# A change to a kernel

A Trainium2 kernel in raw Bass. Each change is traced through the code before it is run; then its result is given, and at the end why.

## The inputs

From the reference program:

~~~python
D_MODEL = 1024
BATCH = 1
SEQ = 256
DEPTH = 2
GRID_W = 64
CTX_LEN = 256
RET_HEADS = 4
RET_QK_HEAD = 128
RET_V_HEAD = 256
RET_QK_WIDTH = RET_HEADS * RET_QK_HEAD
RET_V_WIDTH = RET_HEADS * RET_V_HEAD
CONV_WIDTH = 1024
CONV_TAPS = 3
D_FF = 2816
CHUNK = 128
N_MOD = 9
ROPE_BASE = 10000.0
NORM_EPS = 1e-6
IN_SECTIONS = (RET_QK_WIDTH, RET_V_WIDTH, RET_QK_WIDTH, RET_V_WIDTH, CONV_WIDTH, CONV_WIDTH, CONV_WIDTH, D_MODEL, D_MODEL)
IN_WIDTH = 2 * RET_QK_WIDTH + 2 * RET_V_WIDTH + 3 * CONV_WIDTH + 2 * D_MODEL
KV_WIDTH = RET_QK_WIDTH + RET_V_WIDTH
kernel_name = "hybrid_retention_shortconv_macaron_dit"
_drawn_inputs = setup_inputs
def setup_inputs(seed: int = 0) -> dict:
    key = jax.random.key(seed)
    ks = jax.random.split(key, 20)
    def nrm(k, shape, scale=1.0):
        return jax.random.normal(k, shape, jnp.float32) * scale
    base_decay = jnp.log1p(-jnp.power(2.0, -5.0 - jnp.arange(RET_HEADS, dtype=jnp.float32)))
    return {
        "x": nrm(ks[0], (BATCH, SEQ, D_MODEL)),
        "c": nrm(ks[1], (BATCH, D_MODEL)),
        "ctx": nrm(ks[2], (BATCH, CTX_LEN, D_MODEL)),
        "c_ctx": nrm(ks[3], (D_MODEL,)),
        "norm_w": 1.0 + nrm(ks[4], (DEPTH, 3, D_MODEL), 0.05),
        "w_mod": nrm(ks[5], (DEPTH, D_MODEL, N_MOD * D_MODEL), 0.3 * D_MODEL ** -0.5),
        "b_mod": nrm(ks[6], (DEPTH, N_MOD * D_MODEL), 0.02),
        "ffn1_w_up": nrm(ks[7], (DEPTH, D_MODEL, 2 * D_FF), D_MODEL ** -0.5),
        "ffn1_w_down": nrm(ks[8], (DEPTH, D_FF, D_MODEL), D_FF ** -0.5),
        "w_in": nrm(ks[9], (DEPTH, D_MODEL, IN_WIDTH), D_MODEL ** -0.5),
        "ret_log_decay": base_decay[None, None, :] * (1.0 + nrm(ks[10], (DEPTH, 2, RET_HEADS), 0.05)),
        "conv_w": nrm(ks[11], (DEPTH, CONV_TAPS, CONV_WIDTH), CONV_TAPS ** -0.5),
        "w_ret_out": nrm(ks[12], (DEPTH, RET_V_WIDTH, D_MODEL), RET_V_WIDTH ** -0.5),
        "w_conv_out": nrm(ks[13], (DEPTH, CONV_WIDTH, D_MODEL), CONV_WIDTH ** -0.5),
        "w_out": nrm(ks[14], (DEPTH, D_MODEL, D_MODEL), D_MODEL ** -0.5),
        "ffn2_w_up": nrm(ks[15], (DEPTH, D_MODEL, 2 * D_FF), D_MODEL ** -0.5),
        "ffn2_w_down": nrm(ks[16], (DEPTH, D_FF, D_MODEL), D_FF ** -0.5),
        "final_norm_w": 1.0 + nrm(ks[17], (D_MODEL,), 0.05),
    }
def setup_inputs(seed=0):
    import zlib
    import numpy as np
    out = dict(_drawn_inputs(seed))
    spreads = {}
    factors = {'c_ctx': 3.007, 'norm_w': 2.982}
    for name, (base, spread) in spreads.items():
        noise = np.random.default_rng([zlib.crc32(name.encode()), seed]).standard_normal(out[name].shape)
        drawn = base * np.exp(spread * noise) if base else spread * noise
        out[name] = __import__('jax').numpy.asarray(drawn.astype(out[name].dtype))
    for name, factor in factors.items():
        out[name] = (out[name] * factor).astype(out[name].dtype)
    return out
~~~

## The kernel

This version passes the check below. Parts that the changes do not touch are left out, as marked.

~~~python
import math
from contextlib import ExitStack
import numpy as np
import concourse.bass as bass
from concourse import mybir
F32 = mybir.dt.float32
F32R = mybir.dt.float32r
ACT = mybir.ActivationFunctionType
ALU = mybir.AluOpType
AXX = mybir.AxisListType.X
P = 128
D = 1024
# ... lines 13 to 15 left out
DEPTH = 2
HEADS, DK, DV = 4, 128, 256
FF = 2816
# ... lines 19 to 22 left out
UW = 1024
SLOTS = 6
LEAD = 3
SECTIONS = 9
# ... lines 27 to 58 left out
HALF = 256
# ... lines 60 to 64 left out
        self.bank, self.use = bank, use
class Stage:
    def __init__(self, kind, layer, T, which=0):
        self.kind, self.layer, self.T, self.which = kind, layer, T, which
# ... lines 69 to 101 left out
def plan():
    p = Plan()
    def stage(kind, layer, T, units, operands=0, which=0):
        s = Stage(kind, layer, T, which)
        s.u, s.n, s.o = p.u, units, p.o
        s.pr, s.gt, s.hc, s.mix, s.score, s.ov, s.on, s.hh = p.pr, p.gt, p.hc, p.mix, p.score, p.ov, p.on, p.hh
# ... lines 108 to 122 left out
    for layer in range(DEPTH):
        last = layer == DEPTH - 1
# ... lines 125 to 161 left out
        after = p.stages[at + 1] if at + 1 < len(p.stages) else None
# ... lines 163 to 169 left out
        elif s.kind in ("up", "k"):
# ... lines 171 to 221 left out
        elif s.kind in ("conv", "gates"):
# ... lines 223 to 234 left out
        elif s.kind in ("down", "out"):
# ... lines 236 to 283 left out
def build(nc, x, c, ctx_in, c_ctx, norm_w, w_mod, b_mod, up1, down1, w_in, log_decay, conv_w,
# ... lines 285 to 296 left out
    XN = place("XN", [P, KT, 2, 512], F32, cursor[0])
    Y = place("Y", [P, KT, 2, 512], F32R)
# ... lines 299 to 321 left out
    XROWS = place("XROWS", [P, 4, D], F32, zone + 65536)
# ... lines 323 to 327 left out
    SQOUT = [place(f"SQOUT{t}", [P, D], F32, zone + 90112 + 4096 * t) for t in range(2)]
# ... lines 329 to 332 left out
    RAWP, LOP, HIP = [[place(f"{n}{i}", [P, KT, 2 * P], dt, cursor[0] + 4 * UW * (SLOTS * m + 2 * i)) for i in range(2)]
# ... lines 334 to 336 left out
    TMP = place("TMP", [P, 4, 512])
# ... lines 338 to 349 left out
    MODS = place("MODS", [P, DEPTH * SECTIONS, 2, KT])
    AMUL = place("AMUL", [P, 2, KT])
    GATE = place("GATE", [P, 2, KT])
    SC = place("SC", [P, 2, KT])
    SS4 = place("SS4", [P, 4])
    LG = place("LG", [P, DEPTH * 2 * HEADS])
# ... lines 356 to 360 left out
    with es:
        B = [es.enter_context(nc.psum_tensor(f"bank{i}", [P, 512], F32)) for i in range(8)]
        def sem(name):
            return es.enter_context(nc.semaphore(name))
        raw_landed = [sem(f"raw_landed{s}") for s in range(SLOTS + 5)]
        mod_landed = [sem(f"mod_landed{s}") for s in range(2)]
        drained = [sem(f"drained{b}") for b in range(8)]
        wm_landed = [sem(f"wm_landed{b}") for b in range(16)]
        c_landed, vec_landed, keep_landed, lg_landed, mixc_landed = (
            sem("c_landed"), sem("vec_landed"), sem("keep_landed"), sem("lg_landed"), sem("mixc_landed"))
        x_landed = [sem("x_landed"), sem("ctx_landed")]
        gate_done, half_copied, taken = sem("gate_done"), sem("half_copied"), sem("taken")
        gates_set, gate_rows, final_landed = sem("gates_set"), sem("gate_rows"), sem("final_landed")
        ht_turned, row_done, xrow_done, xsq_done, ssb_done = (
            sem("ht_turned"), sem("row_done"), sem("xrow_done"), sem("xsq_done"), sem("ssb_done"))
        xroot_done, xinv_done, xn_left, xn_right, xn_turned, scaled, dense = (
            sem("xroot_done"), sem("xinv_done"), sem("xn_left"), sem("xn_right"), sem("xn_turned"), sem("scaled"),
            sem("dense"))
        hi_done, lo_done, unit_done, half_done, tail_added, high_added = (
            sem("hi_done"), sem("lo_done"), sem("unit_done"), sem("half_done"), sem("tail_added"), sem("high_added"))
        prod_done, ophi_done, oplo_done, mix_done = (
            sem("prod_done"), sem("ophi_done"), sem("oplo_done"), sem("mix_done"))
        sq_done, sqsum_done, ss_done, rb_done = (
            sem("sq_done"), sem("sqsum_done"), sem("ss_done"), sem("rb_done"))
        y_done, yhi_done, ylo_done, amul_done, gate_set = (
            sem("y_done"), sem("yhi_done"), sem("ylo_done"), sem("amul_done"), sem("gate_set"))
        rot_landed = [sem("k_swapped"), sem("q_swapped")]
        rope_part, rope_done = sem("rope_part"), sem("rope_done")
        kq_hi, kq_lo = sem("kq_hi"), sem("kq_lo")
        v_hi, v_lo, p_hi, p_lo = sem("v_hi"), sem("v_lo"), sem("p_hi"), sem("p_lo")
        exp_done, dec_part, dec_done = sem("exp_done"), sem("dec_part"), sem("dec_done")
        score_done, ov_done, osq_done, osum_done, on_done = (
            sem("score_done"), sem("ov_done"), sem("osq_done"), sem("osum_done"), sem("on_done"))
        hss_done, hrb_done = sem("hss_done"), sem("hrb_done")
        half_row_done, half_scaled, half_base_done = (
            sem("half_row_done"), sem("half_scaled"), sem("half_base_done"))
        mod_step, mod_fin, mod_spread, mods_ready = (
            sem("mod_step"), sem("mod_fin"), sem("mod_spread"), sem("mods_ready"))
        mod_summed = sem("mod_summed")
        small_set, vec_turned, x_turned = (
            sem("small_set"), sem("vec_turned"), sem("x_turned"))
        c_turned, sc_wide, wm_used, cols_done, mods0_done = (
            sem("c_turned"), sem("sc_wide"), sem("wm_used"), sem("cols_done"), sem("mods0_done"))
        x_summed, ctx_summed, x_rooted, x_inverse, diag_done, rb0_done = (
# ... lines 405 to 414 stand in the diff
        last_u = pl.u
        def spare(tensor, j, n):
            return tensor[:, j:j + n, :, HALF:2 * HALF]
        def strip(slot, raw=False):
            home = (S if raw else Z) if slot < SLOTS + 4 else (XN if raw else Y)
# ... lines 420 to 449 left out
        TCOLS = (slice(0, P), slice(P, 2 * P))
        HCOLS = (slice(0, HALF), slice(HALF, 2 * HALF))
# ... lines 452 to 474 left out
        def _(sp):
            def load(u, src):
                slot = pl.slot[u]
                if u in pl.spreads:
                    sp.wait_ge(mod_fin, 8 * (pl.spreads[u] - 1))
                    for j in range(1, 4):
                        for q in range(4):
                            sp.dma_start(MRQ[32 * q:32 * q + 32, j, :], MRQ[32 * (q ^ j):32 * (q ^ j) + 32, 0, :]
                                         ).then_inc(mod_spread, 16)
                if pl.prior[u] is not None:
                    sp.wait_ge(unit_done, pl.prior[u] + 1)
# ... lines 486 to 488 left out
                else:
                    dst = dst.rearrange("p c a n -> p (c a) n")
                    if src.shape[1] == KT:
                        for e in range(2):
                            sp.dma_start(dst[:, :, e * P:(e + 1) * P], src.rearrange("p (b e) n -> p b e n", e=2)[:, :, e, :]
# ... lines 494 to 496 left out
                sp.dma_start(dst, src).then_inc(raw_landed[slot], 16)
# ... lines 498 to 500 left out
            for t, src in enumerate((x[0], ctx_in[0])):
                sp.dma_start(XROWS[:, 2 * t:2 * t + 2, :], src.rearrange("(t p) d -> p t d", p=P)
                             ).then_inc(x_landed[t], 16)
                if t == 0:
                    sp.dma_start(CK[:], keep_in).then_inc(keep_landed, 16)
            for s in stages:
                if s.kind == "ada":
                    up_s, wu = follows(s), UP[0][0]
                    def load_mod(b):
                        g, sec, k0 = b // 4, 1 - b % 4 // 2, 4 * (b % 2)
# ... lines 511 to 525 stand in the diff
                        load(s.u + cc, block_of(w, 0, KT, (cc // 2) * P + (cc % 2) * FF))
                elif s.rows:
                    w = (w_out[s.layer] if s.kind == "out" else DOWN[s.which][s.layer])
                    for cc in range(s.n):
                        load(s.u + cc, w.rearrange("(k p) n -> p k n", p=P)[:, cc:cc + 1, :])
                elif s.kind == "down":
                    w = DOWN[s.which][s.layer]
# ... lines 533 to 535 left out
                elif s.kind in ("k", "q", "g", "out", "conv", "gates"):
# ... lines 537 to 541 left out
                    if s.kind == "conv":
                        r = stages[stages.index(s) - 2]
                        sp.wait_ge(ov_done, r.ov + r.nO * HEADS)
                    for cc in range(s.n):
                        if s.wide and s.kind == "conv" and cc == 12:
                            sp.wait_ge(gates_set, 2)
                            sp.wait_ge(ov_done, pl.ov)
                            for i in range(2):
                                sp.dma_start(MODACC[0:1, i, :], MR[:, KT * i:KT * i + KT]).then_inc(gate_rows, 16)
                            sp.dma_start(final_row, final_w.partition_broadcast(P).rearrange("p (j n) -> p j n", n=HALF)
                                         ).then_inc(final_landed, 16)
                        if s.wide and s.kind == "gates" and cc < 7:
                            sp.wait_ge(gate_rows, 32 + 16 * cc)
                            n = 2 ** cc
                            sp.dma_start(MODACC[n:2 * n, :, :], MODACC[0:n, :, :]).then_inc(gate_rows, 16)
# ... lines 557 to 563 left out
                elif s.kind == "final":
                    for t in range(2):
                        sp.wait_ge(left_done, t + 1)
                        sp.dma_start(out[0, t * P:(t + 1) * P, 0:512], TMP[:, 2 * t, :]).then_inc(out_stored, 16)
                    sp.wait_ge(out_stored, 64)
        @block.tensor
        def _(pe):
# ... lines 571 to 576 left out
            def wide_unit(u, bank, X, cols, operands):
                pe.wait_ge(hi_done, u + 1)
# ... lines 579 to 582 left out
                pe.wait_ge(lo_done, u + 1)
# ... lines 584 to 586 left out
            def unit(s, cc, acc, X, k0=0, nk=KT, first=True, end=True, operands=None):
# ... lines 588 to 592 left out
                pe.wait_ge(lo_done, u + 1)
# ... lines 594 to 621 left out
            def first_four(s, after_out, between):
                for cc in range(3):
                    bank_wait(pe, s.acc[cc])
                pe.wait_ge(lo_done, s.u + 3)
                for h, cols in enumerate(HCOLS):
# ... lines 627 to 633 left out
                    if h == 0:
                        bank_wait(pe, s.acc[3])
                        pe.wait_ge(lo_done, s.u + 4)
# ... lines 637 to 642 left out
            def last_half(s, tail, X, h, cols):
                acc = s.half_acc[h][0]
                bank_wait(pe, acc)
                for part, u in enumerate(tail):
                    nk = min(KT, JF - KT * part)
                    pe.wait_ge(hi_done, u + 1)
# ... lines 649 to 651 left out
                    pe.wait_ge(lo_done, u + 1)
# ... lines 653 to 685 left out
            def row_stage(s, X, operands, between=None):
                last = s.n - 5
                for k in range(last):
                    pe.wait_ge(lo_done, s.u + k + 1)
# ... lines 690 to 695 left out
                for i in range(4):
# ... lines 697 to 699 left out
                    for k in range(last, s.n):
                        if i == 0:
                            pe.wait_ge(lo_done, s.u + k + 1)
# ... lines 703 to 718 left out
            def row_units(s, t, between=None):
                if t == 0:
                    for cc in range(4):
                        bank_wait(pe, s.acc[cc])
                        pe.wait_ge(lo_done, s.u + cc + 1)
# ... lines 724 to 740 left out
            def keep_clock(n, bank=6):
                for _ in range(n):
                    mm(B[bank][:, 0:P], ONES[:], ONES[:], start=True, stop=True)
            def sumsq(s, h):
                bank_wait(pe, follows(s).ss_acc[h])
                pe.wait_ge(sqsum_done, last_add(s, h))
                cols = HCOLS[h]
                mm(B[4][:, 0:HALF], ONES[:], SQACC[:, cols], start=True, stop=True).then_inc(ss_done, 1)
            pe.wait_ge(small_set, 1)
            keep_clock(16, 3)
# ... lines 751 to 754 left out
            keep_clock(6, 3)
            for s in stages:
                T = s.T
                if s.kind == "ada":
                    up_s = follows(s)
                    def modulation(b):
                        g, sec = b // 4, 1 - b % 4 // 2
                        acc = s.rows[g]
                        if b % 4 == 0:
                            bank_wait(pe, acc)
                        pe.wait_ge(wm_landed[b], 16)
                        for kk in range(4):
                            ins = mm(B[acc.bank][32 * kk:32 * kk + 32, 0:GROUP], SCW[:, 4 * (b % 2) + kk, sec, :],
                                     WM[b][:, kk, :], start=(b % 4 == 0), stop=(b % 4 == 3),
                                     tile_position=(0, 32 * kk))
                        ins.then_inc(wm_used, 1)
                    def columns(g):
                        acc = s.cols_acc[g]
                        bank_wait(pe, acc)
                        drain_wait(pe, s.rows[g])
                        for m in range(2):
# ... lines 776 to 793 stand in the diff
                        for cc in units:
# ... lines 795 to 802 stand in the diff
                    for half in range(2):
                        pe.wait_ge(x_landed[half], 16)
                        for k in range(KT):
                            if half == 0:
                                bank_wait(pe, s.turn[k])
                            for t in range(2 * half, 2 * half + 2):
                                ins = nc.tensor.transpose(B[s.turn[k].bank][:, t * P:(t + 1) * P],
                                                          XROWS[:, t, k * P:(k + 1) * P], ident)
                            if half == 1:
                                ins.then_inc(x_turned, 1)
                    bank_wait(pe, s.vec_acc)
                    pe.wait_ge(vec_landed, 16 * 5)
                    for g in range(2):
# ... lines 816 to 830 stand in the diff
                    keep_clock(6, s.turn[7].bank)
# ... lines 832 to 839 stand in the diff
                        columns(g + 1)
                        high_low(2 * g + 1, four)
                        low_high(2 * g + 1, four)
                    high_high(KT - 2, four)
                    high_low(KT - 2, four)
                    low_high(KT - 2, four)
                    for cc in range(4):
                        high_high(KT - 1, (cc,))
                        high_low(KT - 1, (cc,))
                        low_high(KT - 1, (cc,))
                elif s.kind in ("up", "k"):
# ... lines 851 to 858 left out
                    for cc in range(4, s.n):
                        unit(s, cc, s.acc[cc], Y)
                elif s.kind == "q":
                    for cc in range(4):
                        unit(s, cc, s.acc[cc], Y)
                elif s.kind == "v":
                    for cc in range(8):
                        half, kp = cc // 4, cc % 4
                        u = s.u + cc
                        pe.wait_ge(lo_done, u + 1)
                        for kk in range(2):
                            k = 2 * kp + kk
                            for tt in range(4):
                                if k == 0:
                                    bank_wait(pe, s.acc[4 * half + tt])
                                for a, w in ((0, 0), (0, 1), (1, 0)):
                                    ins = mm(B[s.acc[4 * half + tt].bank][:], Y[:, k, a, tt * P:(tt + 1) * P],
# ... lines 876 to 967 left out
                elif s.kind in ("down", "out"):
# ... lines 969 to 980 left out
                    for h, cols in enumerate(HCOLS):
                        for i, u in enumerate(tail):
# ... lines 983 to 987 left out
                            if h == 0:
                                pe.wait_ge(lo_done, u + 1)
# ... lines 990 to 999 left out
        def _(act):
            A = nc.scalar.activation
            split_at = [0]
            def split_upto(u):
                while split_at[0] <= min(u, last_u - 1):
# ... lines 1005 to 1007 left out
                    A(weights(v, 0), raw_weights(v), ACT.Copy).then_inc(hi_done, 1)
# ... lines 1009 to 1019 left out
            def square(s, n, h, acc):
# ... lines 1021 to 1031 left out
                else:
                    if n > 2:
                        act.wait_ge(sqsum_done, s.add[n - 2, None])
                    dst = TMP[:, n % 2, cols]
                A(dst, H[:, n, cols], ACT.Square).then_inc(sq_done, 1)
# ... lines 1037 to 1040 left out
            def y_hi(s, h, ks):
                cols = HCOLS[h]
                which = 2 * s.which if s.kind == "up" else 1
                shift = MODS[:, SECTIONS * s.layer + 3 * which, h, :]
                for k in ks:
                    act.wait_ge(y_done, KT * s.halves[h] + k + 1)
                    A(Y[:, k, 0, cols], TMP[:, k % 4, cols], ACT.Identity, bias=shift[:, k:k + 1]).then_inc(yhi_done, 1)
# ... lines 1048 to 1050 left out
            def first_upper(s, cc, dst):
                act.wait_ge(left_units, 3 * s.border + cc + 1)
                A(dst[:, HCOLS[0]], B[s.acc[cc].bank][:, HALF:2 * HALF], ACT.Copy).then_inc(first_copied, 1)
                act.wait_ge(unit_done, s.u + cc + 1)
                A(dst[:, HCOLS[1]], B[s.second[cc].bank][:, HALF:2 * HALF], ACT.Copy).then_inc(first_copied, 1)
# ... lines 1056 to 1061 left out
            def row_square(r, t, c):
# ... lines 1063 to 1066 left out
                A(halves2(CV[:]), xrow(t, c), ACT.Square, accum_out=SS4[:, 2 * t + c:2 * t + c + 1]).then_inc(xsq_done, 1)
            def row_base(r, t):
                act.wait_ge(xsq_done, 4 * r + 2 * t + 1)
                A(SSB[:, t:t + 1], SS4[:, 2 * t:2 * t + 1], ACT.Identity, bias=EPST[:, 0:1], scale=1.0 / D).then_inc(ssb_done, 1)
            def row_root(r, t):
                act.wait_ge(xsq_done, 4 * r + 2 * t + 2)
                act.wait_ge(ssb_done, 2 * r + t + 1)
                A(RT4[:, t:t + 1], SS4[:, 2 * t + 1:2 * t + 2], ACT.Sqrt, bias=SSB[:, t:t + 1], scale=1.0 / D
# ... lines 1075 to 1080 left out
            def y_rows(s, t, ks):
                for k in ks:
                    act.wait_ge(y_done, KT * s.halves[t] + k + 1)
                    A(Y[:, k, 0, TCOLS[t]], TMP[:, k % 4, 0:P], ACT.Copy).then_inc(yhi_done, 1)
# ... lines 1085 to 1103 left out
                act.dma_start(CROWS[r:r + KT, :], src.rearrange("(r p) -> r p", p=P)).then_inc(c_landed, 16)
            for g, parts in enumerate((
                    ((b_mod[0], 0), (norm_w.rearrange("l i d -> (l i d)"), 72), (final_w, 120)),
                    ((b_mod[1], 0), (conv_w.rearrange("l i d -> (l i d)"), 72)))):
# ... lines 1108 to 1126 stand in the diff
                    def rows_out(g):
                        acc = s.rows[g]
                        act.wait_ge(wm_used, 4 * g + 4)
# ... lines 1130 to 1140 stand in the diff
                    def y0(*ks):
# ... lines 1142 to 1163 stand in the diff
                    if s.joint:
                        A(RT4[:, 3:4], EPST[:, 0:1], ACT.Silu)
                        split_upto(s.u + 4)
# ... lines 1167 to 1172 stand in the diff
                            upper_half(s, cc, TMP[:, o % 2, HALF:2 * HALF])
                            if j > 0:
                                operand_hi(s, o - 1, Z, product=s.pr + j)
                            drain_wait(act, s.acc[cc])
# ... lines 1177 to 1224 left out
                elif s.rows:
# ... lines 1226 to 1228 left out
                    for t in range(2):
# ... lines 1230 to 1234 left out
                        else:
                            for e in range(2):
                                act.wait_ge(xrow_done, 8 + e)
                                act.wait_ge(xsq_done, 7 + e)
                                A(CV[:, 0:HALF], xrow(1, 1)[:, e, :], ACT.Square, accum_out=SSQ[:, e:e + 1]).then_inc(xsq_done, 1)
# ... lines 1240 to 1295 left out
                elif s.kind == "v":
                    act.wait_ge(mixc_landed, 16 * (s.layer + 1))
                    act.wait_ge(lg_landed, 16)
# ... lines 1299 to 1465 left out
        def _(dve):
# ... lines 1467 to 1531 left out
            def norm_scale(s):
                which = 2 * s.which if s.kind == "up" else 1
# ... lines 1534 to 1545 left out
            def norm(s, h, before=None):
                which = 2 * s.which if s.kind == "up" else 1
                shift = section(s.layer, 3 * which)
                cols, y = HCOLS[h], KT * s.halves[h]
                def y_lo(k):
                    dve.wait_ge(yhi_done, y + k + 1)
                    V_.scalar_tensor_tensor(Y[:, k, 1, cols], TMP[:, k % 4, cols], shift[:, h, k:k + 1],
                                            Y[:, k, 0, cols].bitcast(F32), ALU.add, ALU.subtract).then_inc(ylo_done, 1)
                for k in range(KT):
                    if k >= 4:
                        dve.wait_ge(ylo_done, y + k - 3)
                    V_.scalar_tensor_tensor(TMP[:, k % 4, cols], H[:, k, cols], AMUL[:, h, k:k + 1], RB[:, cols],
                                            ALU.mult, ALU.mult).then_inc(y_done, 1)
# ... lines 1559 to 1568 left out
            def set_gate(s):
# ... lines 1570 to 1572 left out
                V_.tensor_scalar(GATE[:], section(s.layer, sec), factor, None, ALU.mult).then_inc(gate_set, 1)
# ... lines 1574 to 1603 left out
            def row_residual(s, r, t, c):
# ... lines 1605 to 1610 left out
                V_.tensor_tensor(part, halves2(B[acc.bank][:]), gate_row(r, c), ALU.mult).then_inc(drained[acc.bank], 1)
                drain_wait(dve, acc)
                V_.tensor_tensor(xrow(t, c), part, xrow(t, c), ALU.add).then_inc(xrow_done, 1)
            def last_residual(s, e):
                part, x = PARTS[:, 1, :, HALF:2 * HALF], xrow(1, 1)
                if e == 0:
                    dve.wait_ge(half_row_done, 1)
                    V_.tensor_tensor(part, halves2(B[s.acc[3].bank][:]), gate_row(1, 1), ALU.mult).then_inc(half_scaled, 1)
                    dve.wait_ge(half_scaled, 1)
                    V_.tensor_tensor(x, part, x, ALU.add).then_inc(xrow_done, 1)
                else:
# ... lines 1622 to 1626 left out
                    V_.tensor_tensor(x[:, 1, :], part[:, 1, :], x[:, 1, :], ALU.add).then_inc(xrow_done, 1)
# ... lines 1628 to 1630 left out
            def xn_rows(t):
# ... lines 1632 to 1634 left out
                V_.tensor_scalar(halves2(SQACC[:]), xrow(t, 0), RT4[:, t:t + 1], None, ALU.mult).then_inc(xn_left, 1)
# ... lines 1636 to 1658 left out
            def merge(s, cc, src, dst=None):
                dve.wait_ge(half_copied, s.hc + cc + 1)
                acc = s.acc[cc]
                V_.tensor_tensor(src if dst is None else dst, B[acc.bank][:, 0:HALF], src, ALU.add
# ... lines 1663 to 1678 left out
            for sec in range(2):
                V_.tensor_copy(SCW[:, :, sec, 2 * sec:2 * sec + 2], SC[:].rearrange("p c k -> p k c")).then_inc(sc_wide, 1)
            for s in stages:
                T, cols = s.T, s.cols
                if s.kind == "ada":
                    def mods0(g):
                        acc = s.cols_acc[g]
                        dve.wait_ge(cols_done, g + 1)
                        drain_wait(dve, s.vec_acc)
                        bias = VT[:, VT_BMOD[0]:VT_BMOD[0] + 2 * KT].rearrange("p (s k) -> p s k", s=2)[:, :, 2 * g:2 * g + 2]
                        total = B[acc.bank][:, 0:8].rearrange("p (m s c) -> p s c m", s=2, c=2)
                        for sec in (1, 0):
                            ins = V_.tensor_tensor(MODS[:, sec, :, 2 * g:2 * g + 2], total[:, sec, :, :],
                                                   bias[:, sec:sec + 1, :].broadcast_to([P, 2, 2]), ALU.add)
                            if sec:
                                ins.then_inc(scale_set, 1)
                        ins.then_inc(drained[acc.bank], 1)
                        dve.wait_ge(scale_set, g + 1)
                        drain_wait(dve, acc)
# ... lines 1698 to 1714 stand in the diff
                            dve.wait_ge(xn_done, k + 1)
                            if k >= 4:
                                dve.wait_ge(y0_lo, k - 3)
                            for h, cs in enumerate(HCOLS):
                                V_.tensor_scalar(TMP[:, k % 4, cs], XN[:, k, 1, cs], AMUL[:, h, k:k + 1],
# ... lines 1720 to 1726 stand in the diff
                    def xn(*ks):
                        for k in ks:
# ... lines 1729 to 1736 stand in the diff
                            V_.tensor_copy(H[:, k, :], B[s.turn[k].bank][:]).then_inc(drained[s.turn[k].bank], 1)
                    h_copy(2)
                    dve.wait_ge(x_rooted, 1)
                    V_.reciprocal(RT4[:], RT4[:]).then_inc(x_inverse, 1)
                    dve.wait_ge(x_inverse, 1)
                    for t in range(4):
                        V_.tensor_scalar(DIAG[:, t * P:(t + 1) * P], CK[:, CK_ID:CK_ID + P], RT4[:, t:t + 1], None,
                                         ALU.mult).then_inc(diag_done, 1)
                    dve.wait_ge(vec_turned, 2)
                    V_.tensor_copy(VT[:, 0:248], B[6][:, 0:248]).then_inc(drained[6], 1)
                    h_copy(4)
# ... lines 1748 to 1767 stand in the diff
                    if s.joint:
                        split_upto(s.u + 4)
                    for cc in range(s.n):
                        u, o = s.u + cc, s.o + cc // 2
# ... lines 1772 to 1774 left out
                        elif s.wide:
# ... lines 1776 to 1780 left out
                            V_.tensor_tensor(TMP[:, 2 + o % 2, cols], TMP[:, 2 + o % 2, HALF:2 * HALF], TMP[:, o % 2, cols],
                                             ALU.mult).then_inc(prod_done, 1)
                        elif s.joint and cc % 2 == 0 and cc < 3:
                            merge_first(s, cc, TMP[:, o % 2, :])
                        elif s.joint and cc == 1:
# ... lines 1786 to 1789 left out
                            V_.tensor_tensor(TMP[:, 2 + o % 2, cols], TMP[:, 2 + o % 2, cols], TMP[:, o % 2, cols], ALU.mult
                                             ).then_inc(first_prod, 1)
                        elif cc % 2 == 1:
# ... lines 1793 to 1799 left out
                            V_.tensor_tensor(TMP[:, 2 + o % 2, cols], B[s.acc[cc].bank][:, cols], TMP[:, o % 2, cols],
                                             ALU.mult).then_inc(drained[s.acc[cc].bank], 1)
# ... lines 1802 to 1835 left out
                elif s.rows:
# ... lines 1837 to 1840 left out
                    for t in range(2):
                        for c in range(2 - t):
                            row_residual(s, 1, t, c)
                            dve.wait_ge(xrow_done, 4 + 2 * t + c + 1)
                            V_.tensor_tensor(halves2(TMP[:, 2 * t + c, :]), xrow(t, c), final_row[:, 2 * c:2 * c + 2, :],
                                             ALU.mult).then_inc(scaled, 1)
# ... lines 1847 to 2149 left out
~~~

## The check

Each version is built for the chip and then run in the instruction-level simulator with its race detector on. The run must end, and the outputs must be finite and agree with the reference within bounds. A version can fail by a data race, a semaphore race, a deadlock, NaN or inf, wrong values, a read of memory that it has not written, or a refusal by the build. The simulator fills memory that was never written with NaN and refuses most reads of bytes that still belong to an earlier tile.

## Change 1, to the kernel above

~~~diff
--- before.py
+++ after.py
@@ -405,10 +405,11 @@
             sem("x_summed"), sem("ctx_summed"), sem("x_rooted"), sem("x_inverse"), sem("diag_done"), sem("rb0_done"))
         xn_done, full_done, y0_hi, y0_lo, scale_set = (
             sem("xn_done"), sem("full_done"), sem("y0_hi"), sem("y0_lo"), sem("scale_set"))
-        pair_hi_done, pair_lo_done = sem("pair_hi_done"), sem("pair_lo_done")
+        pair_hi_done, pair_lo_done, y0_right = sem("pair_hi_done"), sem("pair_lo_done"), sem("y0_right")
         left_units, first_copied, first_gate, first_prod, keys_copied = (
             sem("left_units"), sem("first_copied"), sem("first_gate"), sem("first_prod"), sem("keys_copied"))
         pair_landed = [[sem(f"pair_landed{i}{g}") for g in range(4)] for i in range(2)]
+        pair_next = [sem(f"pair_next{i}") for i in range(2)]
         left_done, right_done, out_stored = sem("left_done"), sem("right_done"), sem("out_stored")
         block = es.enter_context(nc.Block())
         UP, DOWN = (up1, up2), (down1, down2)
@@ -511,15 +512,18 @@
                         w = w_mod[0].rearrange("(k p) n -> p k n", p=P)
                         sp.dma_start(WM[b][:], w[:, k0:k0 + 4, sec * D + g * GROUP:sec * D + (g + 1) * GROUP]
                                      ).then_inc(wm_landed[b], 16)
-                    def load_pair(i, g):
+                    def load_pair(i, ks):
                         v = wu.rearrange("(k p) n -> p k n", p=P)
-                        sp.dma_start(RAWP[i][:, 2 * g:2 * g + 2, :], v[:, 2 * g:2 * g + 2, i * FF:i * FF + 2 * P]
-                                     ).then_inc(pair_landed[i][g], 16)
+                        sp.dma_start(RAWP[i][:, ks, :], v[:, ks, i * FF:i * FF + 2 * P]).then_inc((pair_next[i] if ks.start == 1 else pair_landed[i][ks.start // 2]), 16)
                     for g in range(4):
                         for b in range(4 * g, 4 * g + 4):
                             load_mod(b)
-                        for i in range(2):
-                            load_pair(i, g)
+                        if g < 2:
+                            for i in range(2):
+                                load_pair(i, slice(g, g + 1))
+                        if g:
+                            for i in range(2):
+                                load_pair(i, slice(2 * g, 2 * g + 2))
                 elif s.kind == "up":
                     w = UP[s.which][s.layer]
                     for cc in range(0 if s.halves else 4, s.n):
@@ -776,18 +780,22 @@
                             ins = mm(B[acc.bank][:, 4 * m:4 * m + 4], ADAROWS[:, g % 2, m * P:(m + 1) * P],
                                      CK[:, CK_COMB:CK_COMB + 4], start=True, stop=True)
                         ins.then_inc(cols_done, 1)
-                    def pair_ready(done, last, g, i):
-                        if g < 3:
-                            pe.wait_ge(done, 2 * g + i + 1)
+                    def pair_ready(done, last, k, i):
+                        if k < 2:
+                            pe.wait_ge(done, 2 * k + i + 1)
+                        elif k < 6:
+                            pe.wait_ge(done, k + 2 + i + 1)
                         else:
                             pe.wait_ge(last, 2 * i + 2)
                     def high_high(k, units):
-                        pe.wait_ge(y0_hi, 2 * k + 2)
+                        pe.wait_ge(y0_hi, 2 * k + 1)
+                        if k == 0:
+                            pe.wait_ge(y0_right, 1)
                         for cc in units:
                             if k == 0:
                                 bank_wait(pe, up_s.acc[cc])
-                            if k % 2 == 0:
-                                pair_ready(pair_hi_done, hi_done, k // 2, cc % 2)
+                            if k % 2 == 0 or k == 1:
+                                pair_ready(pair_hi_done, hi_done, k, cc % 2)
                             mm(B[cc][:], wblock(cc, 0, k), Y[:, k, 0, :], start=(k == 0), stop=False)
                     def high_low(k, units):
                         pe.wait_ge(y0_lo, k + 1)
@@ -795,8 +803,8 @@
                             mm(B[cc][:], wblock(cc, 0, k), Y[:, k, 1, :], start=False, stop=False)
                     def low_high(k, units):
                         for cc in units:
-                            if k % 2 == 0:
-                                pair_ready(pair_lo_done, lo_done, k // 2, cc % 2)
+                            if k % 2 == 0 or k == 1:
+                                pair_ready(pair_lo_done, lo_done, k, cc % 2)
                             ins = mm(B[cc][:], wblock(cc, 1, k), Y[:, k, 0, :], start=False, stop=(k == KT - 1))
                             if k == KT - 1:
                                 ins.then_inc(unit_done, 1)
@@ -816,15 +824,14 @@
                         n = P if g == 0 else 120
                         nc.tensor.transpose(B[6][:, g * P:g * P + n], VROWS[0:n, g, :], ident[0:n, 0:n]
                                             ).then_inc(vec_turned, 1)
+                    pe.wait_ge(sc_wide, 2)
+                    modulation(0)
+                    modulation(1)
                     bank_wait(pe, s.rb_acc)
                     pe.wait_ge(diag_done, 4)
                     mm(B[s.rb_acc.bank][:], ONES[:], DIAG[:], start=True, stop=True).then_inc(rb0_done, 1)
-                    pe.wait_ge(sc_wide, 2)
-                    modulation(0)
-                    modulation(1)
                     modulation(2)
                     drain_wait(pe, s.turn[7])
-                    keep_clock(2, s.turn[7].bank)
                     modulation(3)
                     keep_clock(2, s.turn[7].bank)
                     columns(0)
@@ -832,8 +839,12 @@
                     four = (0, 2, 1, 3)
                     for g in range(3):
                         high_high(2 * g, four)
-                        high_low(2 * g, four)
-                        low_high(2 * g, four)
+                        if g == 0:
+                            low_high(0, four)
+                            high_low(0, four)
+                        else:
+                            high_low(2 * g, four)
+                            low_high(2 * g, four)
                         for b in range(4 * g + 4, 4 * g + 8):
                             modulation(b)
                         high_high(2 * g + 1, four)
@@ -1108,19 +1119,14 @@
                 for src, r in parts:
                     rows = src.rearrange("(r p) -> r p", p=P)
                     act.dma_start(VROWS[r:r + rows.shape[0], g, :], rows).then_inc(vec_landed, 16)
-            lg = log_decay.rearrange("l d h -> (l d h)")
-            act.dma_start(LG[:], lg.partition_broadcast(P)).then_inc(lg_landed, 16)
             act.wait_ge(small_set, 2)
             A(RT4[:, 0:1], EPST[:, 0:1], ACT.Silu)
             act.wait_ge(c_turned, 1)
             A(SC[:].rearrange("p c k -> p (c k)"), B[6][:, 0:2 * KT], ACT.Silu).then_inc(drained[6], 1)
             A(RT4[:, 1:2], EPST[:, 0:1], ACT.Sqrt)
             act.wait_ge(x_landed[0], 16)
-            for t in range(3):
-                if t == 2:
-                    act.wait_ge(x_landed[1], 16)
-                    act.wait_ge(x_summed, 1)
-                A(SQOUT[t % 2][:], XROWS[:, t, :], ACT.Square, accum_out=SS4[:, t:t + 1]).then_inc(x_summed, 1)
+            for t in range(2):
+                A(SQOUT[t][:], XROWS[:, t, :], ACT.Square, accum_out=SS4[:, t:t + 1]).then_inc(x_summed, 1)
             for s in stages:
                 T, cols = s.T, s.cols
                 if s.kind == "ada":
@@ -1130,11 +1136,10 @@
                         if g >= 2:
                             act.wait_ge(cols_done, g - 1)
                         A(ADAROWS[:, g % 2, :], B[acc.bank][:, 0:GROUP], ACT.Copy).then_inc(drained[acc.bank], 1)
-                    def pair_hi(i, g):
-                        ks = slice(2 * g, 2 * g + 2)
-                        act.wait_ge(pair_landed[i][g], 16)
+                    def pair_hi(i, ks):
+                        act.wait_ge(pair_next[i] if ks.start == 1 else pair_landed[i][ks.start // 2], 16)
                         ins = A(HIP[i][:, ks, :], RAWP[i][:, ks, :], ACT.Copy)
-                        if g < 3:
+                        if ks.start < 6:
                             ins.then_inc(pair_hi_done, 1)
                         else:
                             ins.then_inc(hi_done, 2)
@@ -1142,22 +1147,26 @@
                         for k in ks:
                             act.wait_ge(mods0_done, k // 2 + 1)
                             act.wait_ge(xn_done, k + 1)
-                            for h, cs in enumerate(HCOLS):
+                            for h, cs in enumerate(HCOLS[:1] if k == 0 else HCOLS):
                                 A(Y[:, k, 0, cs], XN[:, k, 1, cs], ACT.Identity, bias=MODS[:, 0, h, k:k + 1],
                                   scale=AMUL[:, h, k:k + 1]).then_inc(y0_hi, 1)
                     def h_copy(*ks):
                         for k in ks:
                             act.wait_ge(x_turned, k + 1)
                             A(H[:, k, :], B[s.turn[k].bank][:], ACT.Copy).then_inc(drained[s.turn[k].bank], 1)
-                    act.wait_ge(x_summed, 3)
-                    act.wait_ge(ctx_summed, 1)
+                    act.wait_ge(x_summed, 2)
+                    act.wait_ge(ctx_summed, 2)
                     A(RT4[:], SS4[:], ACT.Sqrt, bias=EPST[:, 0:1], scale=1.0 / D).then_inc(x_rooted, 1)
-                    h_copy(0, 3, 1, 7, 5, 6)
+                    h_copy(3, 0, 1, 7, 5, 6)
                     for g in range(4):
                         rows_out(g)
-                        pair_hi(0, g)
-                        pair_hi(1, g)
+                        pairs = slice(2 * g, 2 * g + 2) if g else slice(0, 1)
+                        pair_hi(0, pairs)
+                        pair_hi(1, pairs)
                         y0(2 * g, 2 * g + 1)
+                        if g == 0:
+                            pair_hi(0, slice(1, 2))
+                            pair_hi(1, slice(1, 2))
                     split_at[0] = 4
                     split_upto(4)
                 elif s.kind == "up":
@@ -1167,6 +1176,9 @@
                     for cc in range(s.n):
                         j, o = cc // 2, s.o + cc // 2
                         step(s.u + cc)
+                        if cc == 8 and s.layer == 0 and s.which == 0:
+                            lg = log_decay.rearrange("l d h -> (l d h)")
+                            act.dma_start(LG[:], lg.partition_broadcast(P)).then_inc(lg_landed, 16)
                         if cc % 2 == 0 and s.wide:
                             if j > 1:
                                 act.wait_ge(gate_done, s.gt + j - 1)
@@ -1698,17 +1710,24 @@
                         w = VT[:, VT_NORM + 2 * g:VT_NORM + 2 * g + 2].rearrange("p (c m) -> p c m", c=1).broadcast_to([P, 2, 2])
                         V_.scalar_tensor_tensor(AMUL[:, :, 2 * g:2 * g + 2], MODS[:, 1, :, 2 * g:2 * g + 2], 1.0, w,
                                                 ALU.add, ALU.mult).then_inc(mods0_done, 1)
-                    def pair_lo(i, g):
-                        ks = slice(2 * g, 2 * g + 2)
-                        if g < 3:
-                            dve.wait_ge(pair_hi_done, 2 * g + i + 1)
+                    def pair_lo(i, ks):
+                        k = ks.start
+                        if k < 2:
+                            dve.wait_ge(pair_hi_done, 2 * k + i + 1)
+                        elif k < 6:
+                            dve.wait_ge(pair_hi_done, k + 2 + i + 1)
                         else:
                             dve.wait_ge(hi_done, 2 * i + 2)
                         ins = V_.tensor_tensor(LOP[i][:, ks, :], RAWP[i][:, ks, :], HIP[i][:, ks, :].bitcast(F32), ALU.subtract)
-                        if g < 3:
+                        if k < 6:
                             ins.then_inc(pair_lo_done, 1)
                         else:
                             ins.then_inc(lo_done, 2)
+                    def y0_right_half():
+                        dve.wait_ge(mods0_done, 1)
+                        dve.wait_ge(xn_done, 1)
+                        V_.tensor_scalar(Y[:, 0, 0, HCOLS[1]], XN[:, 0, 1, HCOLS[1]], AMUL[:, 1, 0:1], MODS[:, 0, 1, 0:1],
+                                         ALU.mult, ALU.add).then_inc(y0_right, 1)
                     def y0_full(*ks):
                         for k in ks:
                             dve.wait_ge(mods0_done, k // 2 + 1)
@@ -1720,7 +1739,9 @@
                                                  MODS[:, 0, h, k:k + 1], ALU.mult, ALU.add).then_inc(full_done, 1)
                     def y0_low(*ks):
                         for k in ks:
-                            dve.wait_ge(y0_hi, 2 * k + 2)
+                            dve.wait_ge(y0_hi, 2 * k + 1)
+                            if k == 0:
+                                dve.wait_ge(y0_right, 1)
                             dve.wait_ge(full_done, 2 * k + 2)
                             V_.tensor_tensor(Y[:, k, 1, :], TMP[:, k % 4, :], Y[:, k, 0, :].bitcast(F32), ALU.subtract
                                              ).then_inc(y0_lo, 1)
@@ -1729,8 +1750,9 @@
                             drain_wait(dve, s.turn[k])
                             V_.tensor_tensor(XN[:, k, 1, :], H[:, k, :], RB[:], ALU.mult).then_inc(xn_done, 1)
                     dve.wait_ge(x_landed[1], 16)
-                    V_.scalar_tensor_tensor(TMP[:, 0:2, :].rearrange("p a n -> p (a n)"), XROWS[:, 3, :], 1.0, XROWS[:, 3, :],
-                                            ALU.mult, ALU.mult, accum_out=SS4[:, 3:4]).then_inc(ctx_summed, 1)
+                    for t in (2, 3):
+                        V_.scalar_tensor_tensor(TMP[:, 2 * t - 4:2 * t - 2, :].rearrange("p a n -> p (a n)"), XROWS[:, t, :], 1.0,
+                                                XROWS[:, t, :], ALU.mult, ALU.mult, accum_out=SS4[:, t:t + 1]).then_inc(ctx_summed, 1)
                     def h_copy(*ks):
                         for k in ks:
                             dve.wait_ge(x_turned, k + 1)
@@ -1748,20 +1770,29 @@
                     dve.wait_ge(rb0_done, 1)
                     V_.tensor_copy(RB[:], B[s.rb_acc.bank][:]).then_inc(drained[s.rb_acc.bank], 1)
                     drain_wait(dve, s.rb_acc)
-                    xn(0, 1, 2, 3, 4, 5)
-                    for g in range(4):
+                    xn(0, 1)
+                    mods0(0)
+                    y0_right_half()
+                    y0_full(0)
+                    pair_lo(0, slice(0, 1))
+                    pair_lo(1, slice(0, 1))
+                    y0_low(0)
+                    y0_full(1)
+                    y0_low(1)
+                    xn(2, 3)
+                    pair_lo(0, slice(1, 2))
+                    pair_lo(1, slice(1, 2))
+                    for g in range(1, 4):
+                        pairs = slice(2 * g, 2 * g + 2)
                         mods0(g)
                         y0_full(2 * g)
-                        if g:
-                            pair_lo(0, g)
+                        pair_lo(0, pairs)
                         y0_low(2 * g)
-                        if not g:
-                            pair_lo(0, g)
-                        pair_lo(1, g)
+                        pair_lo(1, pairs)
                         y0_full(2 * g + 1)
                         y0_low(2 * g + 1)
-                        if not g:
-                            xn(6, 7)
+                        if g < 3:
+                            xn(2 * g + 2, 2 * g + 3)
                     split_at[0] = 4
                     split_upto(4)
                 elif s.kind == "up":
~~~

### Trace

1. The diff, in order.
- Semaphores: adds `y0_right` and `pair_next[0..1]`.
- SP: `load_pair(i, ks)` loads k=0, k=1, 2:4, 4:6 and 6:8 separately into RAWP.
- PE: new counts in `pair_ready`; `high_high` waits `y0_hi` 2k+1 plus `y0_right`; `low_high` also checks k=1.
- PE order: modulation(0) and (1) move ahead of the rb matmul; one `keep_clock` goes; `low_high(0)` precedes `high_low(0)`.
- ACT: the LG DMA moves to cc==8 of the first up stage. ACT squares XROWS 0 and 1 only. `pair_hi` takes slices, y0 for k=0 writes the left half only, and `h_copy` starts 3, 0.
- DVE: squares rows 2 and 3 into TMP and SS4. `y0_right_half` is new, `pair_lo` takes slices, and xn is interleaved.

2. Semaphore budget. The printed list comes to about 149 with the three additions, against the 256 per NeuronCore that the Trainium skill gives in its overview. There is room.

3. Pair loads. At g=0, `load_pair(i, slice(0, 1))` goes to `pair_landed[i][0]`. At g=1, slice(1, 2) goes to `pair_next[i]` and slice(2, 4) to `pair_landed[i][1]`. At g=2 and g=3, starts 4 and 6 go to indices 2 and 3. Each semaphore gets one DMA of 16, and `pair_hi` selects by the same expression and waits 16. k = 0..7 are covered once each. No two DMAs share a semaphore, so a wait for 16 means the whole piece has landed.

4. Counts of `pair_hi_done`. ACT at g=0 issues pair_hi on 0:1 for i=0,1 (1, 2), then y0(0,1), then 1:2 (3, 4). At g=1 slice 2:4 gives 5, 6; at g=2 slice 4:6 gives 7, 8. At g=3 `ks.start < 6` is false, so `hi_done` rises to 2, then 4. `pair_ready` asks 2k+i+1: 1, 2 at k=0 and 3, 4 at k=1. It asks k+2+i+1: 5, 6 at k=2 and 7, 8 at k=4. At k=6 it asks 2i+2 of the last semaphore. k=3, 5 and 7 are covered by the preceding even k. All agree.

5. `pair_lo_done`. DVE issues 0:1 (1, 2), 1:2 (3, 4), 2:4 (5, 6), 4:6 (7, 8), then `lo_done` by 2 each. Its waits on `pair_hi_done` use the same formulas, so each LOP write follows the HIP write it subtracts. `low_high` at k=0 and k=1 waits for its own piece.

6. `y0_hi` now gets 1 at k=0 and 2 at each later k, so after k it stands at 2k+1: 1, 3, 5, ..., 15. `high_high` and `y0_low` ask exactly that. At k=0 both also ask `y0_right` 1, so both halves of Y[:, 0, 0, :] are written before PE or DVE reads them. Could another wait still ask 16? No printed one does.

7. `y0_right_half`. It reads XN[:, 0, 1, 256:512], AMUL[:, 1, 0:1] and MODS[:, 0, 1, 0:1]. DVE waits `mods0_done` 1 and `xn_done` 1, and `mods0(0)` and `xn(0, 1)` come just before. Two fp32 [P, 1] scalars share a dtype, which the Trainium skill's VectorE page requires. The same form is used in `y0_full`; the F32R output is as for the low part. MULT then ADD equals ACT's scale and bias, and the low part subtracts the value actually stored, so rounding is carried.

8. Overlap of XN and Y. XN is placed at `cursor[0]` and Y follows with no explicit address, so they look like the same bytes. Then Y[:, 0, 1, :] written by `y0_low(0)` overwrites XN[:, 0, 1, :]. Its readers are ACT's left half, `y0_right_half` and `y0_full(0)`. `y0_low` waits `y0_hi` 1, `y0_right` 1 and `full_done` 2, so all three are finished. Later xn calls write their own k only: xn(2, 3) touches k=2,3 while PE reads k=0,1. No conflict.

9. The squares. t=2 writes TMP[:, 0:2] and t=3 writes TMP[:, 2:4]; both read XROWS after `x_landed[1]`. ACT waits `x_summed` 2 and `ctx_summed` 2 before the Sqrt over SS4, so all four columns are written. TMP is next written by `y0_full(0)`, after `x_rooted`, which follows both increments. ACT's rows 0 and 1 need only `x_landed[0]`, and SQOUT[0] and SQOUT[1] are each used once, so the dropped self-wait is not needed. A leftover wait for `x_summed` 3 is not printed.

10. PE order of rb. modulation(0) waits the bank of `s.rows[0]`, `sc_wide` 2 and `wm_landed`; modulation(1) waits only its WM. None of these needs `rb0_done` unless rows[0] takes rb's bank after it. The bank plan is left out. The swap to `h_copy(3, 0, ...)` fits two distinct banks, with the rows bank wanted first, but does not prove it. DVE's path to `diag_done` goes through `x_rooted`, and ACT's through the sums; neither needs modulation. `rows_out(0)` waits `wm_used` 4, reached after rb. `drain_wait(pe, s.turn[7])` still stands ahead of the remaining `keep_clock`.

11. Cycle test at g=0. DVE: xn(0, 1), then mods0(0) on `cols_done` 1. PE's columns(0) needs rows[0] drained by ACT, whose rows_out(0) follows its h_copies. ACT's y0(0, 1) needs `mods0_done` 1 and `xn_done` 2, both given. DVE `pair_lo(0, 0:1)` needs `pair_hi_done` 1, issued before y0. `y0_low(1)` needs `y0_hi` 3. The 1:2 pair_lo needs 3 and 4, issued by ACT after y0 without waiting on DVE.

12. Cycle test later. PE at g=0 runs modulation 4..7 and high_high(1), then columns(1), which needs rows_out(1). ACT's wait there is `wm_used` 8, already met. mods0(1) waits `cols_done` 2. y0(2, 3) needs `mods0_done` 2 and `xn_done` 4, and xn(2, 3) precedes mods0(1). At g=1 and g=2, xn(4, 5) and xn(6, 7) come before the next y0 pair. rows_out(2) waits `cols_done` 1 and rows_out(3) waits 2, both earlier. `y0_full(4)` waits `y0_lo` 1, for TMP slot 0. `y0_low(7)` waits `y0_hi` 15 and `full_done` 16. No cycle appears.

13. Accumulation order. Neither of the swapped calls at k=0 starts or stops a bank; `high_high(0)` starts it and k=7's `low_high` stops it. `low_high(0)` follows the `y0_right` wait on PE.

14. LG. The new DMA issues once, at layer 0, which 0, cc 8. The printed consumer waits `act.wait_ge(lg_landed, 16)` in stage v, later on ACT. An earlier reader is not printed. `vec_landed` stays 5 DMAs, 80.

15. Weighing. The riskiest new access is DVE's right half of Y with its XN overlap; `dve.wait_ge(y0_right, 1)` in `y0_low` and PE's matching wait close it. The residual risk is the unseen bank plan behind the moved rb matmul, where a shared bank would deadlock. All counts agree, so a pass is forecast.

Verdict before the run: it passes the check (chance of passing: 85 in 100).

### Result

The version passed the check. It also gave the right result on a Trainium2 chip.

## Why change 1 passed

A near version failed with a semaphore race:

~~~text
SemaphoreRace: Activation (I-12948) waits for semaphore $236 pair_landed00 >= 16, which can be met by SP (I-165) (incremented it to 16) and also by SP (I-171) (incremented it to 32): on hardware the wait may pass after either.
~~~

From that version to this one:

~~~diff
--- before.py
+++ after.py
@@ -410,4 +410,5 @@
             sem("left_units"), sem("first_copied"), sem("first_gate"), sem("first_prod"), sem("keys_copied"))
         pair_landed = [[sem(f"pair_landed{i}{g}") for g in range(4)] for i in range(2)]
+        pair_next = [sem(f"pair_next{i}") for i in range(2)]
         left_done, right_done, out_stored = sem("left_done"), sem("right_done"), sem("out_stored")
         block = es.enter_context(nc.Block())
@@ -514,5 +515,5 @@
                     def load_pair(i, ks):
                         v = wu.rearrange("(k p) n -> p k n", p=P)
-                        sp.dma_start(RAWP[i][:, ks, :], v[:, ks, i * FF:i * FF + 2 * P]).then_inc(pair_landed[i][ks.start // 2], 16)
+                        sp.dma_start(RAWP[i][:, ks, :], v[:, ks, i * FF:i * FF + 2 * P]).then_inc((pair_next[i] if ks.start == 1 else pair_landed[i][ks.start // 2]), 16)
                     for g in range(4):
                         for b in range(4 * g, 4 * g + 4):
@@ -1137,5 +1138,5 @@
                         A(ADAROWS[:, g % 2, :], B[acc.bank][:, 0:GROUP], ACT.Copy).then_inc(drained[acc.bank], 1)
                     def pair_hi(i, ks):
-                        act.wait_ge(pair_landed[i][ks.start // 2], 32 if ks.start == 1 else 16)
+                        act.wait_ge(pair_next[i] if ks.start == 1 else pair_landed[i][ks.start // 2], 16)
                         ins = A(HIP[i][:, ks, :], RAWP[i][:, ks, :], ACT.Copy)
                         if ks.start < 6:
~~~

The easiest place to break is the arrival count for the first two `RAWP` pieces. `load_pair(i, slice(0, 1))` and `load_pair(i, slice(1, 2))` both have `ks.start // 2` equal to 0, so that index alone sends both DMAs to `pair_landed[i][0]`.

The near version did exactly that, with `32 if ks.start == 1 else 16` on the waiting side. Its message names Activation (I-12948) waiting for `pair_landed00 >= 16`, met by SP (I-165) at 16 and by SP (I-171) at 32. I-165 is likely the k=0 load and I-171 the k=1 load of `i` = 0.

The rule comes from the message and a skill page. The Trainium skill's DMA page says that a DMA's increments come from up to 16 independently finishing engines, so with two DMAs in flight on one semaphore an early part of the second can fill the first's count; it asks for one semaphore per in-flight slot. Whether the near version reads stale `RAWP` bytes on a chip is not shown.

Here `pair_next[i] if ks.start == 1 else pair_landed[i][ks.start // 2]` stands on both the increment and the wait. Each semaphore gets one DMA of 16 and one threshold, 16. The other moved counts also agree.

The trace in hindsight. Step 3 decided it: "No two DMAs share a semaphore, so a wait for 16 means the whole piece has landed". That rules out the near version's fault, although step 15 ranked the Y and XN overlap as riskier.

The recount of step 2 gives 149 printed semaphores. The message adds that `pair_landed00` is $236 with 136 declared before it, so if numbering is consecutive the last is $248 and the margin below 256 is small.

Step 8 inferred the overlap from a `place` whose body is left out. Step 10 rested on the unseen bank plan, and step 14 on no unseen earlier `LG` reader. The result settles the doubts in 10 and 14 for these runs.

To carry over. When a change splits a DMA load into smaller pieces, recompute the semaphore index for each piece: two in-flight pieces that land on one semaphore make the lower wait ambiguous, so give each piece its own if it is waited for before the other.
